# A change to a kernel

A Trainium2 kernel in raw Bass. Each change is traced through the code before it is run; then its result is given, and at the end why.

## The inputs

From the reference program:

~~~python
D_MODEL = 2048
BATCH = 1
SEQ = 256
DEPTH = 2
DEC_BATCH = 8
DEC_SEQ = 8
PAST_LEN = 2048
PAGE_SIZE = 128
N_EVEN = (DEPTH + 1) // 2
N_ODD = DEPTH // 2
ATTN_HEADS = 16
KV_HEADS = 4
HEAD_DIM = 64
GQA_GROUP = ATTN_HEADS // KV_HEADS
ATTN_WIDTH = ATTN_HEADS * HEAD_DIM
KV_WIDTH = KV_HEADS * HEAD_DIM
WINDOW = 128
HGRN_DK = 128
HGRN_DV = 128
HGRN_HEADS = (D_MODEL // 2) // HGRN_DK
HGRN_WIDTH = HGRN_HEADS * HGRN_DK
HGRN_VWIDTH = HGRN_HEADS * HGRN_DV
HGRN_CHUNK = 64
CONV_WIDTH = D_MODEL
CONV_K = 3
EVEN_IN = 2 * ATTN_WIDTH + 2 * KV_WIDTH + 2 * HGRN_WIDTH + 2 * HGRN_VWIDTH
EVEN_MIX = ATTN_WIDTH + HGRN_VWIDTH
ODD_IN = 4 * CONV_WIDTH
RMS_EPS = 1e-6
MASK_VALUE = -1e30
MIN_FORGET = 1e-20
kernel_name = 'hybrid_swa_hgrn2_shortconv_step'
_drawn_inputs = setup_inputs
def setup_inputs(seed: int = 0) -> dict:
    key = jax.random.key(seed)
    k = jax.random.split(key, 21)
    f32 = jnp.float32
    def nrm(kk, shape, scale):
        return jax.random.normal(kk, shape, f32) * scale
    return {
        'x_prompt': nrm(k[0], (BATCH, SEQ, D_MODEL), 1.0),
        'x_sample': nrm(k[1], (DEC_BATCH, DEC_SEQ, D_MODEL), 1.0),
        'cache_k': nrm(k[2], (N_EVEN, DEC_BATCH, WINDOW, KV_HEADS, HEAD_DIM), 1.0),
        'cache_v': nrm(k[3], (N_EVEN, DEC_BATCH, WINDOW, KV_HEADS, HEAD_DIM), 1.0),
        'state_hgrn': nrm(k[4], (N_EVEN, DEC_BATCH, HGRN_HEADS, HGRN_DK, HGRN_DV), 0.5),
        'state_conv': nrm(k[5], (N_ODD, DEC_BATCH, CONV_K - 1, CONV_WIDTH), 1.0),
        'c_prompt': nrm(k[6], (BATCH, D_MODEL), 1.0),
        'c_sample': nrm(k[7], (DEC_BATCH, D_MODEL), 1.0),
        'norm_w': 1.0 + nrm(k[8], (DEPTH, D_MODEL), 0.02),
        'ada_w': nrm(k[9], (DEPTH, D_MODEL, 3 * D_MODEL), 0.5 * D_MODEL ** -0.5),
        'ada_b': nrm(k[10], (DEPTH, 3 * D_MODEL), 0.02),
        'even_w_in': nrm(k[11], (N_EVEN, D_MODEL, EVEN_IN), D_MODEL ** -0.5),
        'even_w_out': nrm(k[12], (N_EVEN, EVEN_MIX, D_MODEL), EVEN_MIX ** -0.5),
        'q_norm_w': 1.0 + nrm(k[13], (N_EVEN, HEAD_DIM), 0.02),
        'k_norm_w': 1.0 + nrm(k[14], (N_EVEN, HEAD_DIM), 0.02),
        'attn_sinks': nrm(k[15], (N_EVEN, ATTN_HEADS), 0.5),
        'hgrn_lb_logits': nrm(k[16], (N_EVEN, HGRN_WIDTH), 0.5),
        'hgrn_norm_w': 1.0 + nrm(k[17], (N_EVEN, HGRN_DV), 0.02),
        'odd_w_in': nrm(k[18], (N_ODD, D_MODEL, ODD_IN), D_MODEL ** -0.5),
        'odd_conv_w': nrm(k[19], (N_ODD, CONV_K, CONV_WIDTH), CONV_K ** -0.5),
        'odd_w_out': nrm(k[20], (N_ODD, CONV_WIDTH, D_MODEL), CONV_WIDTH ** -0.5),
    }
def setup_inputs(seed=0):
    import zlib
    import numpy as np
    out = dict(_drawn_inputs(seed))
    spreads = {}
    factors = {'q_norm_w': 42.924, 'k_norm_w': 8.572, 'attn_sinks': 64.0, 'hgrn_norm_w': 24.144}
    for name, (base, spread) in spreads.items():
        noise = np.random.default_rng([zlib.crc32(name.encode()), seed]).standard_normal(out[name].shape)
        drawn = base * np.exp(spread * noise) if base else spread * noise
        out[name] = __import__('jax').numpy.asarray(drawn.astype(out[name].dtype))
    for name, factor in factors.items():
        out[name] = (out[name] * factor).astype(out[name].dtype)
    return out
~~~

## The kernel

This version passes the check below. Parts that the changes do not touch are left out, as marked.

~~~python
from contextlib import ExitStack
import concourse.bass as bass
from concourse import mybir
F32 = mybir.dt.float32
F32R = mybir.dt.float32r
ALU = mybir.AluOpType
ACT = mybir.ActivationFunctionType
AX = mybir.AxisListType
ds = bass.ds
P = 128
D = 2048
KC = D // P
SEQ, NB, NJ = 256, 8, 8
NS = NB * NJ
T = SEQ + NS
# ... lines 16 to 18 left out
HEADS, KVH, HD, WIN = 16, 4, 64, 128
HH, DK = 8, 128
EPS = 1e-6
# ... lines 22 to 24 left out
U_KV, U_Q, U_QB, U_F, U_I, U_ZA, U_ZB, U_OUT0, U_IN1, U_OUT1 = 0, 2, 6, 10, 14, 18, 22, 26, 34, 66
U_END = 74
C_Q, C_K, C_V, C_QB, C_S, C_KB, C_I, C_Z = 0, 8, 10, 12, 20, 28, 36, 44
C_END = 60
# ... lines 29 to 33 left out
class Steps:
    def __init__(self, eng, sem):
        self.eng, self.sem, self.n, self.reg, self.per = eng, sem, 0, None, 0
    def __call__(self, ins):
        ins.then_inc(self.sem, 1)
        self.n += 1
        return ins
    def settle(self):
        self.eng.wait_ge(self.sem, self.n if self.reg is None else self.reg * self.per + self.n)
# ... lines 43 to 48 left out
def hybrid_step_kernel(nc, a, o):
    ctx = ExitStack()
    def sem(name):
        return ctx.enter_context(nc.semaphore(name))
# ... lines 53 to 70 left out
    acts = sb("acts", [P, C_END, T])
    yh = sb("yh", [P, KC, T], F32R, o_acts + C_Y * T * 4)
    yl = sb("yl", [P, KC, T], F32R, o_acts + (C_Y + KC) * T * 4)
    ident = sb("ident", [P, P])
    ones = sb("ones", [P, P])
    blk = sb("blk", [P, P])
# ... lines 77 to 91 left out
    small = sb("small", [P, 32])
    lb = sb("lb", [P, 4, HH])
    stmp = sb("stmp", [P, 2 * NS])
    norm = sb("norm", [P, 1280])
    soft = sb("soft", [P, 1280])
# ... lines 97 to 104 left out
    qn, kn, hn = (vecs[:, V2 + 88 + n:V2 + 89 + n] for n in range(3))
    def cols(c0, n, w, rows=P):
        return acts[0:rows, c0:c0 + (n * w + T - 1) // T, :].rearrange("p c t -> p (c t)")[:, 0:n * w].rearrange(
            "p (n w) -> p n w", n=n)
    xnat = cols(0, 3, D)
    cnat = cols(20, 1, D, NSEQ)
    scnat = cols(28, 1, D, 2 * NB)
    vnat1 = cols(36, 1, P, 96)
    vnat2 = cols(37, 1, P, 91)
    m8 = cols(38, 1, WIN + NB * 72, NJ)
# ... lines 115 to 129 stand in the diff
    vn = scratch("vn", [P, 3, P], 2688)
    ken = scratch("ken", [P, 3, P], 3072)
    sctmp = scratch("sctmp", [P, 3, 448], 3456)
    stt_ = scratch("stt", [P, 3, 64], 4800)
    sst = scratch("sst", [P, 4, P], 4992)
    s0 = scratch("s0", [P, 2, NB, P], 5504)
    vz = scratch("vz", [NS, NB, P], 7552)
    osb = scratch("osb", [P, T], 8576)
    osq = scratch("osq", [P, T], 8896)
    fg = scratch("fg", [P, T], 9216)
    om = scratch("om", [P, 2, T], 9536)
    xspill = nc.dram_tensor("xspill", [P, KC * T], F32, kind="Internal").ap()
    bank = [ctx.enter_context(nc.psum_tensor(f"bank{n}", [P, 512], F32)) for n in range(4)]
    pproj = ctx.enter_context(nc.psum_tensor("pproj", [P, 4, 512], F32))
    s_wq = [sem(f"w_landed{n}") for n in range(4)]
    s_aq = [sem(f"ada_landed{n}") for n in range(4)]
    s_cst, s_vec, s_xin, s_cin, s_scin = (sem(x) for x in ("const_landed", "vec_landed", "x_landed", "c_landed", "sc_landed"))
    hi_ready, lo_ready, quarter_used = (sem(x) for x in ("hi_ready", "lo_ready", "quarter_used"))
    h_sq, xc_new, lb_exp = sem("squared"), sem("x1_written"), sem("lb_exp")
    hp_out = sem("prompt_state_stored")
    bank_free = [sem("bank_free0"), sem("bank_free1")]
    h_hi, h_ready, hb_ready = sem("h_hi"), sem("h_ready"), sem("hb_ready")
    ada_acc, ada_out, ada_sel, mod_done = (sem(x) for x in ("ada_acc", "ada_out", "ada_sel", "mod_done"))
    pool_s, dve_s, act_s = sem("pool_steps"), sem("dve_steps"), sem("act_steps")
    consts = sem("consts")
    s_tp, s_tpe = sem("start_transposed"), sem("start_evacuated")
    vecs_done = sem("vecs_done")
    csig, cond_done = sem("csig"), sem("cond_done")
    spilled, x1_loaded = sem("x_spilled"), sem("x_reloaded")
    ss_done, ss_sum, ms_ready, rs_ready = sem("ss_done"), sem("ss_summed"), sem("ms_ready"), sem("rs_ready")
    sqr = sem("sq_ready")
    xc_act = sem("xt_written")
# ... lines 162 to 168 stand in the diff
        sem(x) for x in ("hg_f", "hg_ln", "hg_diff", "hg_exp", "hg_weighted", "hg_vT", "hg_v", "hg_kT", "hg_k"))
    g_sc, g_st, g_u, g_s, g_o, g_osq, g_sum, g_ms, g_y, g_g, g_x = (
        sem(x) for x in ("hg_scores", "hg_masked", "hg_update", "hg_state", "hg_out", "hg_outsq", "hg_sum", "hg_mean",
                         "hg_rsqrt", "hg_gated", "hg_samples"))
    s0_in, hs_out, g_vz = [sem("s0_landed0"), sem("s0_landed1")], sem("state_stored"), sem("hg_vz")
    e_u, e_cs, e_cst, e_cso, cs_out = sem("u_ready"), sem("cin_ready"), sem("cs_transposed"), sem("cs_evac"), sem("cs_stored")
    e_z, e_y, e_yh = sem("z1_sigmoid"), sem("y_f32"), sem("y_hi")
    f_x, f_t, f_e, y_out = sem("x2_ready"), sem("x2_transposed"), sem("y_evac"), sem("y_stored")
    passthru = sem("cache_copied")
    def wview(w):
# ... lines 179 to 192 left out
    def loop(eng, n, body, *steps):
        if n == 1:
            body(0)
            return
        with eng.Fori(0, n) as i:
            for s, per in steps:
                s.enter(i, per)
            body(i)
        for s, _ in steps:
            s.leave(n)
# ... lines 203 to 218 left out
    def _(sp):
# ... lines 220 to 225 left out
        for n, name in ((0, "q_norm_w"), (1, "k_norm_w")):
            for half in range(2):
                sp.dma_start(vnat2[88 + n:89 + n, 0, 64 * half:64 * half + 64], a[name]).then_inc(s_vec, 16)
# ... lines 229 to 231 left out
        sp.dma_start(xnat[0:NS, 2, :], a["x_sample"].rearrange("b j d -> (b j) d")).then_inc(s_xin, 16)
        sp.dma_start(scnat[:, 0, :], a["state_conv"].rearrange("l b r d -> (l b r) d")).then_inc(s_scin, 16)
        def load_ada(G, col, layer, wait):
            for s in range(4):
                if wait:
                    sp.wait_ge(ada_acc, G)
                sp.dma_start(adaw[:, s], w_ada[layer][:, QK * s:QK * s + QK, ds(col, UC)]).then_inc(s_aq[s], 16)
        def load_unit(U, w, col, wait=True):
            for q in range(4):
                if wait:
                    sp.wait_ge(lo_ready, 4 * U + q - 3)
                sp.dma_start(raw[:, q], w[:, QK * q:QK * q + QK, ds(col, UC)]).then_inc(s_wq[q], 16)
# ... lines 244 to 246 left out
        for name, U0, n, w, col, _, G0 in phases:
            def body(i):
# ... lines 249 to 269 left out
    def _(pool):
        g = nc.gpsimd
        steps = Steps(pool, pool_s)
        def st(ins):
            steps(ins)
            steps.settle()
# ... lines 276 to 320 left out
        for n, (src, dst) in enumerate((("cache_k", "ck_s"), ("cache_v", "cv_s"))):
# ... lines 322 to 329 left out
        for n, (src, dp, dst) in enumerate(((knat, "ck_p", "ck_s"), (vnat, "cv_p", "cv_s"))):
# ... lines 331 to 364 left out
        for u in range(8):
# ... lines 366 to 369 left out
            pool.dma_start(o["y_s"].rearrange("b j d -> (b j) d")[:, c], ynat[0:NS, 2, c]).then_inc(y_out, 16)
# ... lines 371 to 378 left out
    def _(pe):
        mm, tr = nc.tensor.matmul, nc.tensor.transpose
        def unit(U, par, oph, opl, opset):
            b0 = 2 * par
            first = not isinstance(U, int) or U >= 2
            if first:
                if isinstance(U, int):
                    pe.wait_ge(bank_free[par], U // 2)
                else:
                    pe.wait_ge(bank_free[par], U[0])
# ... lines 389 to 425 left out
        tr(bank[1][:, 96:96 + 91], vnat2[:, 0, :], ident[0:91, 0:91]).then_inc(s_tp, 1)
# ... lines 427 to 430 left out
        mm(bank[3][:, 0:WIN], rep8[:], m8[:, 0, 0:WIN], start=True, stop=True).then_inc(s_tp, 1)
        pe.wait_ge(s_tpe, 4)
        mm(bank[3][:, 0:512], rep8[:], m8[:, 0, WIN:WIN + 512], start=True, stop=True).then_inc(s_tp, 1)
        pe.wait_ge(s_tpe, 5)
        pe.wait_ge(s_xin, 48)
        for c in range(KC):
            if c >= 2:
                pe.wait_ge(xc_act, c - 1)
            for t in range(3):
                r = P if t < 2 else NS
                last = tr(bank[2 + c % 2][:, t * P:t * P + r], xnat[0:r, t, c * P:c * P + P], ident[0:r, 0:r])
            last.then_inc(s_tp, 1)
        pe.wait_ge(cond_done, 1)
        ada_accumulate(0, True)
        ada_select(0, True)
        with pe.Fori(1, GA) as i:
            ada_accumulate(i)
            ada_select(i)
        def norm_sum(layer):
# ... lines 450 to 455 stand in the diff
                for p in range(2):
                    if G0 is not None:
                        ada_accumulate(G0 + 2 * i + p)
                    if isinstance(i, int):
                        unit(U0 + 2 * i + p, p, hh, hl, opset)
                    else:
# ... lines 462 to 501 stand in the diff
                        kc, rows = kv // 2, slice(64 * (kv % 2), 64 * (kv % 2) + 64)
                        qs = qs2[rows, kc, b, :, :].rearrange("p r j -> p (r j)")
                        out = ps[32 * kv:32 * kv + 32, 192 * e:192 * e + 192]
# ... lines 505 to 545 stand in the diff
        def hgrn_scores(h):
            hbuf = hbufs[h % 2]
            if h >= 1:
                pe.wait_ge(g_ksb, h)
            for t in range(3):
                r = P if t < 2 else NS
                last = tr(bank[3][0:r, t * P:t * P + P], acts[:, C_I + h, t * P:t * P + r], ident[:])
            last.then_inc(g_vt, 1)
            if h >= 1:
                pe.wait_ge(g_st, h)
            pe.wait_ge(g_w, h + 1)
# ... lines 557 to 567 left out
            mm(bank[2][0:64, 192:256], kk[:, SEQ:T], qq[:, SEQ:T], start=True, stop=True).then_inc(g_sc, 1)
# ... lines 569 to 575 left out
        for h in range(HH):
# ... lines 577 to 580 left out
            for half in range(2):
                rows = slice(64 * half, 64 * half + 64)
# ... lines 583 to 586 left out
                pe.wait_ge(g_u, 3 * h + half + 1)
# ... lines 588 to 602 left out
            for c in range(4):
                rows, t = slice(64 * (c % 2), 64 * (c % 2) + 64), c // 2
# ... lines 605 to 609 left out
                mm(out, vn[rows, t, :], stt_[rows, t, :], start=(c == 0), stop=True).then_inc(g_o, 1)
            pe.wait_ge(g_osq, h + 1)
            mm(pproj[:, 3, 0:T], ones[:], osq[:], start=True, stop=True).then_inc(g_sum, 1)
# ... lines 613 to 649 left out
    def _(act):
        A = nc.scalar.activation
        st = Steps(act, act_s)
        def split_hi(U, q):
# ... lines 654 to 656 left out
            A(wh[:, q], raw[:, q], ACT.Copy).then_inc(hi_ready, 1)
        def around(U, evac, last=False):
# ... lines 659 to 667 left out
        def ada_evac(G, first=False):
# ... lines 669 to 671 left out
            A(adas[:], bank[0][:, 0:UC], ACT.Copy).then_inc(ada_out, 1)
        act.wait_ge(s_tp, 1)
        A(soft[:, 0:KC * NSEQ], bank[0][:, 0:KC * NSEQ], ACT.Sigmoid).then_inc(csig, 1)
        act.wait_ge(s_tp, 2)
        A(vecs[:, 0:187], bank[1][:, 0:187], ACT.Copy).then_inc(vecs_done, 1)
        act.wait_ge(s_tp, 3)
        A(sct[:], bank[2][:, 0:256].rearrange("p (c r) -> p c r", c=KC), ACT.Copy).then_inc(s_tpe, 3)
        act.wait_ge(s_tp, 4)
        A(smask[:, 0:WIN], bank[3][:, 0:WIN], ACT.Copy).then_inc(s_tpe, 1)
        act.wait_ge(s_tp, 5)
        A(smask[:, WIN:WIN + 512], bank[3][:, 0:512], ACT.Copy).then_inc(s_tpe, 1)
        for c in range(KC):
            act.wait_ge(s_tp, 6 + c)
            ps = bank[2 + c % 2][:, 0:T]
            if c >= 2:
                act.wait_ge(sqr, c)
            A(xsq[:, c % 2, :], ps, ACT.Square).then_inc(h_sq, 1)
            A(acts[:, C_X0 + c, :], ps, ACT.Copy).then_inc(xc_act, 1)
# ... lines 690 to 693 left out
            split_hi(0, q)
        def rsqrt(out, in_):
            st(A(out, in_, ACT.Ln))
            st.settle()
            return A(out, out, ACT.Exp, scale=-0.5)
        def modulate(layer):
            act.wait_ge(ms_ready, layer + 1)
            rsqrt(rstd, hb[:, 0, :]).then_inc(rs_ready, 1)
            def body(i):
                for e in range(2):
# ... lines 704 to 709 stand in the diff
            def body(i):
                for p in range(2):
# ... lines 712 to 717 stand in the diff
                    def evac():
                        if name == "kv":
                            A(acts[:, C_K + 2 * p:C_K + 2 * p + 2, :], ps, ACT.Copy).then_inc(bank_free[p], 1)
                        elif name == "q":
                            store(C_Q)
                        elif name == "qb":
                            store(C_QB, float(DK) ** -0.5)
                        elif name == "i":
                            store(C_I)
                        elif name == "f":
                            A(acts[:, ds(C_S + 4 * i + 2 * p, 2), :], ps, ACT.Sigmoid)
                            A(acts[:, ds(C_KB + 4 * i + 2 * p, 2), :], ps, ACT.Sigmoid, scale=-1.0)\
                                .then_inc(bank_free[p], 1)
# ... lines 731 to 777 stand in the diff
            act.wait_ge(g_f, h + 1)
            A(fg[:], fg[:], ACT.Ln, scale=16.0).then_inc(g_ln, 1)
        def decays(h):
            act.wait_ge(g_d, h + 1)
            A(hbufs[h % 2][:], hbufs[h % 2][:], ACT.Exp).then_inc(g_e, 1)
        def rows_of_v(h):
            act.wait_ge(g_vt, h + 1)
            if h >= 1:
                act.wait_ge(g_vz, h)
            A(vn[:, 0:2, :], bank[3][:, 0:256].rearrange("p (t k) -> p t k", t=2), ACT.Copy)
            A(vn[0:NS, 2, :], bank[3][0:NS, 256:384], ACT.Copy).then_inc(g_vsb, 1)
        def rows_of_k(h):
            act.wait_ge(g_kt, h + 1)
            A(ken[:, 0:2, :], bank[3][:, 0:256].rearrange("p (t k) -> p t k", t=2), ACT.Copy)
            A(ken[0:NS, 2, :], bank[3][0:NS, 256:384], ACT.Copy).then_inc(g_ksb, 1)
# ... lines 793 to 797 left out
        for h in range(HH):
# ... lines 799 to 802 left out
            A(osq[:], pproj[:, 3, 0:T], ACT.Square).then_inc(g_osq, 1)
# ... lines 804 to 806 left out
            rsqrt(om[:, 1, :], om[:, 0, :]).then_inc(g_y, 1)
# ... lines 808 to 814 left out
        for c in range(KC):
            A(hh[:, c, :], acts[:, C_Z + c, :], ACT.Copy).then_inc(h_hi, 1)
        def out0(i):
            for p in range(2):
                U = U_OUT0 + 2 * i + p
                def evac():
                    act.wait_ge(xc_new, 2 * i + p + 1)
                    A(hb, acts[:, ds(C_X1 + 4 * i + 2 * p, 2), :], ACT.Square).then_inc(h_sq, 1)
# ... lines 823 to 825 left out
        def in1(i):
            ada_evac(40 + i)
            for k in range(4):
                U = U_IN1 + 4 * i + k
                ps = pproj[:, 2 * (k % 2):2 * (k % 2) + 2, 0:T]
                def evac():
                    if k == 0:
                        act.wait_ge(bank_free[1], U_IN1 // 2 + 2 * i - 1)
                        A(u_sb, ps, ACT.Copy).then_inc(e_u, 1)
                    elif k == 3:
                        act.wait_ge(h_ready, 1 + 3 * KC + 2 * i)
                        A(sz, ps, ACT.Sigmoid).then_inc(e_z, 1)
                around(U, evac)
                if k == 3:
                    for m in range(2):
                        act.wait_ge(e_y, 2 * i + m + 1)
                        A(yh[:, ds(2 * i + m, 1), :], gc[:, m:m + 1, :], ACT.Copy).then_inc(e_yh, 1)
        loop(act, 8, in1)
        for jb in range(8):
            act.wait_ge(e_cst, jb + 1)
            A(soft_cs[0:2, jb * UC:jb * UC + UC], bank[2][0:2, 0:UC], ACT.Copy)
            A(soft_cs[32:48, jb * UC:jb * UC + UC], bank[3][0:16, 0:UC], ACT.Copy).then_inc(e_cso, 1)
# ... lines 848 to 859 left out
    def _(dve):
        V = nc.vector
        st = Steps(dve, dve_s)
        tt, tsc, stt = V.tensor_tensor, V.tensor_scalar, V.scalar_tensor_tensor
        def split_lo(U, q):
            dve.wait_ge(hi_ready, 4 * U + q + 1)
            tt(wl[:, q], raw[:, q], wh[:, q].bitcast(F32), ALU.subtract).then_inc(lo_ready, 1)
        def around(U, evac, last=False):
# ... lines 868 to 877 left out
        def mod_out(G):
            dve.wait_ge(ada_sel, G + 1)
            tt(mods[:, ds(2 * G, 2), :], bank[1][:, 0:2 * NSEQ].rearrange("p (m s) -> p m s", m=2),
               adab[:, ds(2 * G, 2)][:, :, None].to_broadcast([P, 2, NSEQ]), ALU.add).then_inc(mod_done, 1)
        def seqs(ap):
            return ap.rearrange("p (b j) -> p b j", j=NJ)
        dve.wait_ge(csig, 1)
        dve.wait_ge(consts, 1)
        tt(cond[:, :, 0:NSEQ], bank[0][:, 0:KC * NSEQ].rearrange("p (c s) -> p c s", c=KC),
           soft[:, 0:KC * NSEQ].rearrange("p (c s) -> p c s", c=KC), ALU.mult).then_inc(cond_done, 1)
# ... lines 888 to 890 left out
        V.memset(small[:, 27:28], 0.0).then_inc(lb_exp, 1)
        V.memset(ssq, 0.0).then_inc(sqr, 1)
        for c in range(KC):
            dve.wait_ge(h_sq, c + 1)
            dve.wait_ge(sqr, c + 1)
            tt(ssq, ssq, xsq[:, c % 2, :], ALU.add).then_inc(sqr, 1)
        dve.wait_ge(sqr, KC + 1)
        V.memset(small[:, 26:27], 0.0).then_inc(ss_done, 1)
# ... lines 899 to 903 left out
        def newton(y, m, t):
            st(tt(t, y, y, ALU.mult))
            st.settle()
            st(stt(t, t, -0.5, m, ALU.mult, ALU.mult))
            st.settle()
            return stt(y, t, 1.5, y, ALU.add, ALU.mult)
        def modulate(layer, cx):
            dve.wait_ge(ss_sum, layer + 1)
            tsc(hb[:, 0, :], bank[2][:, 0:T], 1.0 / D, EPS, ALU.mult, ALU.add).then_inc(ms_ready, 1)
# ... lines 913 to 919 left out
            if layer == 0:
                V.memset(small[:, 28:29], 0.0).then_inc(h_ready, 1)
            def body(i):
                dve.wait_ge(h_ready, 1 + KC * 2 * layer + 2 * i)
                for e in range(2):
# ... lines 925 to 930 left out
                    st.settle()
                    st(tt(seqs(h[:, SEQ:T]), seqs(h[:, SEQ:T]), s1c[:, 1:NSEQ][:, :, None].to_broadcast([P, NB, NJ]),
                          ALU.mult))
                    st.settle()
                    tsc(h[:, 0:SEQ], h[:, 0:SEQ], s1c[:, 0:1], sh[:, 0:1], ALU.mult, ALU.add)
                    tt(seqs(h[:, SEQ:T]), seqs(h[:, SEQ:T]), sh[:, 1:NSEQ][:, :, None].to_broadcast([P, NB, NJ]),
                       ALU.add).then_inc(hb_ready, 1)
                for e in range(2):
                    dve.wait_ge(h_hi, KC * 2 * layer + 2 * i + e + 1)
                    c = 2 * i + e
# ... lines 941 to 946 stand in the diff
                for p in range(2):
                    U = U0 + 2 * i + p
                    evac = None
                    if name in ("za", "zb"):
                        def evac():
                            dve.wait_ge(z_sig, U - U_ZA + 1)
# ... lines 953 to 992 stand in the diff
                st(stt(pj, ps[:, 0:384], HD ** -0.5, pmask[:], ALU.mult, ALU.add))
            else:
                b = 2 * (j - HEADS)
                pv, psv = pj.rearrange("p (e k) -> p e k", e=2), ps[:, 0:384].rearrange("p (e k) -> p e k", e=2)
                st(stt(pv[:, :, 0:WIN], psv[:, :, 0:WIN], HD ** -0.5,
                       smask[:, 0:WIN][:, None, :].to_broadcast([P, 2, WIN]), ALU.mult, ALU.add))
                st(stt(pv[:, :, WIN:192], psv[:, :, WIN:192], HD ** -0.5,
                       smask[:, WIN + NS * b:WIN + NS * b + 2 * NS].rearrange("p (e k) -> p e k", e=2), ALU.mult, ALU.add))
            st.settle()
            V.reduce_max(nm[:, 6:7], pj[:, 0:c], AX.X)
# ... lines 1003 to 1042 stand in the diff
        st(V.reciprocal(lb[:, 2, :], lb[:, 1, :]))
        st.settle()
        st(tt(lb[:, 1, :], lb[:, 1, :], lb[:, 2, :], ALU.mult))
        st.settle()
        st(tt(lb[:, 2, :], lb[:, 1, :], lb[:, 1, :], ALU.subtract))
        st.settle()
        st(tsc(lb[:, 3, :], lb[:, 2, :], -1.0, 1.0, ALU.mult, ALU.add))
        st.settle()
        SPANS = ((0, SEQ, LEVELS), (NL * SEQ, NS, LEVELS[3:]))
        def forget(h):
            sg, kk = acts[:, C_S + h, :], acts[:, C_KB + h, :]
# ... lines 1054 to 1057 left out
            tsc(fg[:], fg[:], 1e-20, None, ALU.max).then_inc(g_f, 1)
# ... lines 1059 to 1080 left out
        def weighted(h):
# ... lines 1082 to 1094 left out
            tt(kd, kd, kk, ALU.mult).then_inc(g_w, 1)
# ... lines 1096 to 1105 left out
        def states(h):
# ... lines 1107 to 1110 left out
            V.tensor_copy(sst[:, 0, :], pproj[:, 0, 0:P]).then_inc(g_s, 1)
            for c in range(1, 4):
                dve.wait_ge(g_s, 4 * h + c)
                stt(sst[:, c, :], sst[:, c - 1, :], b[:, 64 * c + 63:64 * c + 64], pproj[:, 0, c * P:c * P + P],
                    ALU.mult, ALU.add).then_inc(g_s, 1)
# ... lines 1116 to 1125 left out
        def mean_square(h):
            dve.wait_ge(g_sum, h + 1)
            tsc(om[:, 0, :], pproj[:, 3, 0:T], 1.0 / DK, EPS, ALU.mult, ALU.add).then_inc(g_ms, 1)
# ... lines 1129 to 1157 left out
        def residual(i, p, gate, out_sem):
            for m in range(2):
# ... lines 1160 to 1162 left out
                ps = pproj[:, 2 * p + m, 0:T]
# ... lines 1164 to 1173 left out
        def out0(i):
            for p in range(2):
                def evac():
                    residual(i, p, 32, xc_new)
                    dve.wait_ge(h_sq, KC + 2 * i + p + 1)
                    for m in range(2):
                        st(tt(ssq, ssq, hb[:, m, :], ALU.add))
                        st.settle()
# ... lines 1182 to 1186 left out
        def in1(i):
            for k in range(4):
                U = U_IN1 + 4 * i + k
                ps = pproj[:, 2 * (k % 2):2 * (k % 2) + 2, 0:T]
                def evac():
                    if k == 0:
                        dve.wait_ge(e_u, i + 1)
                        V.memset(small[:, 28:29], 0.0).then_inc(bank_free[0], 1)
                        for m in range(2):
                            V.tensor_copy(cin[:, m, 258:338].rearrange("p (b c) -> p b c", c=10)[:, :, 0:2],
                                          sct[:, ds(2 * i + m, 1), :].rearrange("p c (b r) -> p (c b) r", r=2))
                    elif k == 1:
                        tt(cin[:, :, 2:258], ps[:, :, 0:SEQ], u_sb[:, :, 0:SEQ], ALU.mult)
                        for m in range(2):
                            cs = cin[:, m, 258:338].rearrange("p (b c) -> p b c", c=10)
                            last = tt(cs[:, :, 2:10], seqs(ps[:, m, SEQ:T]), seqs(u_sb[:, m, SEQ:T]), ALU.mult)
                        st(last)
                        st.settle()
                        V.memset(small[:, 28:29], 0.0).then_inc(bank_free[1], 1)
                        for m in range(2):
                            cs = cin[:, m, 258:338].rearrange("p (b c) -> p b c", c=10)
                            cl = cslast[:, ds(2 * i + m, 1), :].rearrange("p c s -> p (c s)")
                            V.tensor_copy(cl[:, 0:2], cin[:, m, 256:258])
                            V.tensor_copy(cl[:, 2:18].rearrange("p (b r) -> p b r", r=2), cs[:, :, 8:10]).then_inc(e_cs, 1)
                        for tap in range(3):
                            for m in range(2):
                                w = cw[:, tap, ds(2 * i + m, 1)]
                                x = cin[:, m, tap:tap + 336]
                                if tap == 0:
                                    st(tsc(cv[:, m, :], x, w, None, ALU.mult))
                                else:
                                    st(stt(cv[:, m, :], x, w, cv[:, m, :], ALU.mult, ALU.add))
                            st.settle()
                    elif k == 2:
                        for m in range(2):
                            tt(gc[:, m, 0:SEQ], ps[:, m, 0:SEQ], cv[:, m, 0:SEQ], ALU.mult)
                            cs = cv[:, m, 256:336].rearrange("p (b c) -> p b c", c=10)
                            last = tt(seqs(gc[:, m, SEQ:T]), seqs(ps[:, m, SEQ:T]), cs[:, :, 2:10], ALU.mult)
                        st(last)
                        st.settle()
                        V.memset(small[:, 28:29], 0.0).then_inc(bank_free[0], 1)
                    else:
                        dve.wait_ge(e_z, i + 1)
                        st(tt(sz, sz, ps, ALU.mult))
                        st.settle()
                        V.memset(small[:, 28:29], 0.0).then_inc(bank_free[1], 1)
                        for m in range(2):
                            tt(gc[:, m, :], gc[:, m, :], sz[:, m, :], ALU.mult).then_inc(e_y, 1)
# ... lines 1235 to 1270 left out
~~~

## The check

Each version is built for the chip and then run in the instruction-level simulator with its race detector on. The run must end, and the outputs must be finite and agree with the reference within bounds. A version can fail by a data race, a semaphore race, a deadlock, NaN or inf, wrong values, a read of memory that it has not written, or a refusal by the build. The simulator fills memory that was never written with NaN and refuses most reads of bytes that still belong to an earlier tile.

## Change 1, to the kernel above

~~~diff
--- before.py
+++ after.py
@@ -115,15 +115,15 @@
     xsq = cols(41, 2, T)
     def scratch(name, shape, off):
         return sb(name, shape, F32, o_h + 4 * off)
-    q2 = scratch("q2", [P, 2, 4, SEQ], 0)
+    p4 = scratch("p4", [P, 4, 384], 0)
     qs2 = scratch("qs2", [P, 2, NB, 4, NJ], 2048)
     knat = scratch("knat", [P, 3, 256], 2560)
     vnat = scratch("vnat", [P, 3, 256], 3328)
     vc = scratch("vc", [P, NB, 256], 4096)
     kct = scratch("kct", [P, NB, 2, P], 6144)
     ckn = scratch("ckn", [P, NB, 256], 8192)
-    p2 = soft[:, 0:768].rearrange("p (a k) -> p a k", a=2)
-    pt = soft[:, 768:1280]
+    pt2 = soft[:, 0:1024].rearrange("p (a k) -> p a k", a=2)
+    ksw = norm[:, 0:2 * T].rearrange("p (c t) -> p c t", c=2)
     HB = NL * SEQ + 3 * NS + 2 * T
     hbufs = [scratch("hbuf0", [P, HB], 0), sb("hbuf1", [P, HB], F32, o_acts)]
     qebs = [scratch("qeb0", [P, T], HB), sb("qeb1", [P, T], F32, o_acts + 4 * HB)]
@@ -162,7 +162,8 @@
     z_sig = sem("z_sigmoid")
     cache_in, kv_out = sem("caches_landed"), sem("kv_stored")
     n_sq, n_sum, n_ms, n_y, n_q = (sem(x) for x in ("qk_squared", "qk_summed", "qk_mean", "qk_rsqrt", "qk_normed"))
-    t_ps, t_sb = sem("kv_transposed"), sem("kv_evacuated")
+    t_ps, t_sb, k_sw, j_rs = sem("kv_transposed"), sem("kv_evacuated"), sem("k_exchanged"), sem("job_scale")
+    q_st, c_ps, c_sb = sem("sample_queries"), sem("cached_k_transposed"), sem("cached_k_ready")
     j_sc, j_max, j_exp, j_p, j_pt, j_ptsb, j_o, j_g = (
         sem(x) for x in ("job_scores", "job_max", "job_exp", "job_probs", "job_pT", "job_pT_sb", "job_out", "job_gated"))
     g_f, g_ln, g_d, g_e, g_w, g_vt, g_vsb, g_kt, g_ksb = (
@@ -450,6 +451,13 @@
             pe.wait_ge(ss_done, layer + 1)
             pe.wait_ge(xc_act, KC)
             mm(bank[2][:, 0:T], ones[:], ssq, start=True, stop=True).then_inc(ss_sum, 1)
+        def head_sums(s):
+            pe.wait_ge(n_sq, s + 1)
+            if not (isinstance(s, int) and s == 0):
+                pe.wait_ge(n_ms, s)
+            for m in range(2):
+                last = mm(bank[2 + m][:, 0:T], blk[:], soft[:, m * T:m * T + T], start=True, stop=True)
+            last.then_inc(n_sum, 1)
         norm_sum(0)
         for name, U0, n, w, col, opset, G0 in phases:
             def body(i):
@@ -462,40 +470,32 @@
                         unit((i + U0 // 2, i * 2 + U0 + p), p, hh, hl, opset)
                     if G0 is not None:
                         ada_select(G0 + 2 * i + p)
+                    if name == "qb":
+                        head_sums(2 * i + p + 1)
             loop(pe, n, body)
+            if name == "q":
+                head_sums(0)
+        sc_ps = [bank[2], bank[3], pproj[:, 0, :]]
+        pt_ps = [bank[0], pproj[:, 2, :]]
+        o_ps = [bank[1], pproj[:, 3, :]]
+        pe.wait_ge(bank_free[0], U_OUT0 // 2)
+        pe.wait_ge(bank_free[1], U_OUT0 // 2)
         pe.wait_ge(mod_done, 40)
-        for s in range(5):
-            pe.wait_ge(n_sq, s + 1)
-            for m in range(2):
-                last = mm(bank[m][:, 0:T], blk[:], soft[:, m * T:m * T + T], start=True, stop=True)
-            last.then_inc(n_sum, 1)
         pe.wait_ge(n_q, 5)
-        for t in range(3):
-            r = P if t < 2 else NS
-            for kc in range(2):
-                tr(bank[2][0:r, kc * P:kc * P + P], acts[:, C_K + kc, t * P:t * P + r], ident[:])
-                last = tr(bank[3][0:r, kc * P:kc * P + P], acts[:, C_V + kc, t * P:t * P + r], ident[:])
-            last.then_inc(t_ps, 1)
-            pe.wait_ge(t_sb, t + 1)
-        pe.wait_ge(cache_in, 32)
-        for g in range(4):
-            if g >= 2:
-                pe.wait_ge(t_sb, 3 + g - 1)
-            for k in range(4):
-                b, kc = 2 * g + k // 2, k % 2
-                last = tr(bank[2 + g % 2][:, k * P:k * P + P], ckn[:, b, kc * P:kc * P + P], ident[:])
-            last.then_inc(t_ps, 1)
-        pe.wait_ge(t_sb, 7)
+        pe.wait_ge(k_sw, 1)
         def scores(j):
-            if j >= 2:
-                pe.wait_ge(j_max, j - 1)
-            ps = bank[2 + j % 2]
+            if j >= 3:
+                pe.wait_ge(j_max, j - 2)
+            ps = sc_ps[j % 3]
             if j < HEADS:
-                kv, r = j // 4, j % 4
-                kc, rows = kv // 2, slice(64 * (kv % 2), 64 * (kv % 2) + 64)
-                mm(ps[:, 0:128], q2[rows, kc, r, 0:128], acts[rows, C_K + kc, 0:128], start=True, stop=True)
-                last = mm(ps[:, 128:384], q2[rows, kc, r, 128:256], acts[rows, C_K + kc, 0:256], start=True, stop=True)
+                kv, rows = j // 4, slice(64 * (j % 2), 64 * (j % 2) + 64)
+                q = acts[rows, C_Q + j // 2, :]
+                k = acts[rows, C_K + kv // 2, :] if kv % 2 == j % 2 else ksw[rows, kv // 2, :]
+                mm(ps[:, 0:128], q[:, 0:128], k[:, 0:128], start=True, stop=True)
+                last = mm(ps[:, 128:384], q[:, 128:256], k[:, 0:256], start=True, stop=True)
             else:
+                pe.wait_ge(c_sb, j - HEADS + 1)
+                pe.wait_ge(q_st, 1)
                 for e in range(2):
                     b = 2 * (j - HEADS) + e
                     for kv in range(KVH):
@@ -505,41 +505,68 @@
                         mm(out[:, 0:WIN], qs, kct[rows, b, kc, :], start=True, stop=True)
                         last = mm(out[:, WIN:192], qs, acts[rows, C_K + kc, SEQ:T], start=True, stop=True)
             last.then_inc(j_sc, 1)
-        scores(0)
-        scores(1)
-        for j in range(20):
+        def probs_t(j):
             pe.wait_ge(j_p, j + 1)
-            pj = p2[:, j % 2, :]
+            if j >= 2:
+                pe.wait_ge(j_ptsb, j - 1)
+            pj, ps = p4[:, j % 4, :], pt_ps[j % 2]
             if j < HEADS:
                 for k in range(3):
-                    last = tr(bank[0][:, k * P:k * P + P], pj[:, k * P:k * P + P], ident[:])
+                    last = tr(ps[:, k * P:k * P + P], pj[:, k * P:k * P + P], ident[:])
             else:
                 for e in range(2):
-                    tr(bank[0][:, e * P:e * P + P], pj[:, 192 * e:192 * e + WIN], ident[:])
-                    last = tr(bank[0][0:NS, 256 + e * P:256 + e * P + P], pj[:, 192 * e + WIN:192 * e + 192], ident[:])
+                    tr(ps[:, e * P:e * P + P], pj[:, 192 * e:192 * e + WIN], ident[:])
+                    last = tr(ps[0:NS, 256 + e * P:256 + e * P + P], pj[:, 192 * e + WIN:192 * e + 192], ident[:])
             last.then_inc(j_pt, 1)
+        def outputs(j):
             pe.wait_ge(j_ptsb, j + 1)
-            if j >= 1:
-                pe.wait_ge(j_g, j)
+            if j >= 2:
+                pe.wait_ge(j_g, j - 1)
+            pt, ps = pt2[:, j % 2, :], o_ps[j % 2]
             if j < HEADS:
                 kv = j // 4
                 rows = slice(64 * (j % 2), 64 * (j % 2) + 64)
                 vs = slice(64 * kv, 64 * kv + 64)
-                mm(bank[1][rows, 0:128], vnat[:, 0, vs], pt[:, 0:128], start=True, stop=True)
-                mm(bank[1][rows, 128:256], vnat[:, 0, vs], pt[:, 128:256], start=True, stop=False)
-                last = mm(bank[1][rows, 128:256], vnat[:, 1, vs], pt[:, 256:384], start=False, stop=True)
+                mm(ps[rows, 0:128], vnat[:, 0, vs], pt[:, 0:128], start=True, stop=True)
+                mm(ps[rows, 128:256], vnat[:, 0, vs], pt[:, 128:256], start=True, stop=False)
+                last = mm(ps[rows, 128:256], vnat[:, 1, vs], pt[:, 256:384], start=False, stop=True)
             else:
                 for e in range(2):
                     b = 2 * (j - HEADS) + e
                     for kv in range(KVH):
                         vs = slice(64 * kv, 64 * kv + 64)
-                        out = bank[1][0:64, P * e + 32 * kv:P * e + 32 * kv + 32]
+                        out = ps[0:64, P * e + 32 * kv:P * e + 32 * kv + 32]
                         mm(out, vc[:, b, vs], pt[:, e * P + 32 * kv:e * P + 32 * kv + 32], start=True, stop=False)
                         last = mm(out, vnat[0:NS, 2, vs], pt[0:NS, 256 + e * P + 32 * kv:256 + e * P + 32 * kv + 32],
                                   start=False, stop=True)
             last.then_inc(j_o, 1)
-            if j + 2 < 20:
-                scores(j + 2)
+        def cached_keys(g):
+            if g == 0:
+                pe.wait_ge(cache_in, 32)
+            else:
+                pe.wait_ge(c_sb, g)
+            for k in range(4):
+                b, kc = 2 * g + k // 2, k % 2
+                last = tr(pproj[:, 1, k * P:k * P + P], ckn[:, b, kc * P:kc * P + P], ident[:])
+            last.then_inc(c_ps, 1)
+        for j in range(3):
+            scores(j)
+        for t, ps in enumerate((bank[0], bank[1], pproj[:, 3, :])):
+            r = P if t < 2 else NS
+            for kc in range(2):
+                tr(ps[0:r, kc * P:kc * P + P], acts[:, C_K + kc, t * P:t * P + r], ident[:])
+                last = tr(ps[0:r, 256 + kc * P:256 + kc * P + P], acts[:, C_V + kc, t * P:t * P + r], ident[:])
+            last.then_inc(t_ps, 1)
+        pe.wait_ge(t_sb, 3)
+        for j in range(20):
+            probs_t(j)
+            if 4 <= j < 8:
+                cached_keys(j - 4)
+            if j + 3 < 20:
+                scores(j + 3)
+            if j >= 1:
+                outputs(j - 1)
+        outputs(19)
         pe.wait_ge(j_g, 20)
         pe.wait_ge(bank_free[0], U_OUT0 // 2)
         pe.wait_ge(bank_free[1], U_OUT0 // 2)
@@ -704,6 +731,14 @@
                     act.wait_ge(hb_ready, KC * layer + 2 * i + e + 1)
                     A(hh[:, ds(2 * i + e, 1), :], hb[:, e:e + 1, :], ACT.Copy).then_inc(h_hi, 1)
             loop(act, KC // 2, body)
+        def head_squares(x, s):
+            if not (isinstance(s, int) and s == 0):
+                act.wait_ge(n_q, s)
+            A(soft[:, 0:2 * T].rearrange("p (m t) -> p m t", m=2), x, ACT.Square).then_inc(n_sq, 1)
+        def head_rsqrt(s):
+            act.wait_ge(n_ms, s + 1)
+            act_y = soft[:, 2 * T:4 * T]
+            rsqrt(act_y, soft[:, 0:2 * T]).then_inc(n_y, 1)
         nc.scalar.preload_act_table_set("natural_log_exp_and_others")
         modulate(0)
         for name, U0, n, w, col, opset, G0 in phases:
@@ -712,6 +747,8 @@
                     U = U0 + 2 * i + p
                     if G0 is not None:
                         ada_evac(G0 + 2 * i + p)
+                    if name == "qb":
+                        head_squares(acts[:, ds(C_Q + 4 * i + 2 * p, 2), :], 2 * i + p + 1)
                     ps = pproj[:, 2 * p:2 * p + 2, 0:T]
                     def store(c, scale=1.0):
                         A(acts[:, ds(c + 4 * i + 2 * p, 2), :], ps, ACT.Copy, scale=scale).then_inc(bank_free[p], 1)
@@ -731,47 +768,61 @@
                         else:
                             act.wait_ge(bank_free[1 - p], i + U0 // 2 + p)
                             A(hb, ps, ACT.Sigmoid).then_inc(z_sig, 1)
+                        if name == "qb":
+                            head_rsqrt(2 * i + p + 1)
                     around(U, evac)
-            loop(act, n, body)
+            if name == "kv":
+                loop(act, n, body)
+                head_squares(acts[:, C_K:C_K + 2, :], 0)
+            else:
+                loop(act, n, body)
+            if name == "q":
+                head_rsqrt(0)
         nc.scalar.preload_act_table_set("natural_log_exp_and_others")
         act.wait_ge(lb_exp, 1)
         A(lb[:, 1, :], lb[:, 0, :], ACT.Exp).then_inc(lb_exp, 1)
-        for s in range(5):
-            if s >= 1:
-                act.wait_ge(n_q, s)
-            A(soft[:, 0:2 * T].rearrange("p (m t) -> p m t", m=2), acts[:, 2 * s:2 * s + 2, :], ACT.Square)\
-                .then_inc(n_sq, 1)
-            act.wait_ge(n_ms, s + 1)
-            rsqrt(soft[:, 2 * T:4 * T], soft[:, 0:2 * T]).then_inc(n_y, 1)
-        for t in range(3):
-            r = P if t < 2 else NS
-            act.wait_ge(t_ps, t + 1)
-            A(knat[0:r, t, :], bank[2][0:r, 0:256], ACT.Copy)
-            A(vnat[0:r, t, :], bank[3][0:r, 0:256], ACT.Copy).then_inc(t_sb, 1)
-        for g in range(4):
-            act.wait_ge(t_ps, 4 + g)
-            A(kct[:, 2 * g:2 * g + 2, :, :], bank[2 + g % 2][:, :].rearrange("p (b c s) -> p b c s", b=2, c=2), ACT.Copy)\
-                .then_inc(t_sb, 1)
+        act.wait_ge(k_sw, 1)
         def exps(j):
             act.wait_ge(j_max, j + 1)
             c = 128 if j < HEADS else 192
-            pj = p2[:, j % 2, :]
-            nm = small[:, 8 * (j % 2):8 * (j % 2) + 8]
+            pj = p4[:, j % 4, :]
+            nm = stmp[:, 8 * (j % 4):8 * (j % 4) + 8]
             sk = sinkp[:, j:j + 1] if j < HEADS else sinks[:, 0:1]
             A(pj[:, 0:c], pj[:, 0:c], ACT.Exp, bias=nm[:, 0:1], accum_out=nm[:, 2:3])
             A(pj[:, c:384], pj[:, c:384], ACT.Exp, bias=nm[:, 1:2], accum_out=nm[:, 3:4])
             A(nm[:, 4:6], nm[:, 0:2], ACT.Exp, bias=sk).then_inc(j_exp, 1)
+        def scaled(j):
+            act.wait_ge(j_rs, j + 1)
+            c = 128 if j < HEADS else 192
+            pj = p4[:, j % 4, :]
+            nm = stmp[:, 8 * (j % 4):8 * (j % 4) + 8]
+            A(pj[:, 0:c], pj[:, 0:c], ACT.Copy, scale=nm[:, 4:5])
+            A(pj[:, c:384], pj[:, c:384], ACT.Copy, scale=nm[:, 5:6]).then_inc(j_p, 1)
+        for t, ps in enumerate((bank[0], bank[1], pproj[:, 3, :])):
+            r = P if t < 2 else NS
+            act.wait_ge(t_ps, t + 1)
+            A(knat[0:r, t, :], ps[0:r, 0:256], ACT.Copy)
+            A(vnat[0:r, t, :], ps[0:r, 256:512], ACT.Copy).then_inc(t_sb, 1)
         act.wait_ge(s_cst, 48)
         exps(0)
         for j in range(20):
+            scaled(j)
             if j + 1 < 20:
                 exps(j + 1)
             act.wait_ge(j_pt, j + 1)
+            if j >= 2:
+                act.wait_ge(j_o, j - 1)
+            pt, ps = pt2[:, j % 2, :], (bank[0], pproj[:, 2, :])[j % 2]
             if j < HEADS:
-                A(pt[:, 0:384], bank[0][:, 0:384], ACT.Copy).then_inc(j_ptsb, 1)
+                A(pt[:, 0:384], ps[:, 0:384], ACT.Copy).then_inc(j_ptsb, 1)
             else:
-                A(pt[:, 0:256], bank[0][:, 0:256], ACT.Copy)
-                A(pt[0:NS, 256:512], bank[0][0:NS, 256:512], ACT.Copy).then_inc(j_ptsb, 1)
+                A(pt[:, 0:256], ps[:, 0:256], ACT.Copy)
+                A(pt[0:NS, 256:512], ps[0:NS, 256:512], ACT.Copy).then_inc(j_ptsb, 1)
+            if 4 <= j < 8:
+                g = j - 4
+                act.wait_ge(c_ps, g + 1)
+                A(kct[:, 2 * g:2 * g + 2, :, :], pproj[:, 1, :].rearrange("p (b c s) -> p b c s", b=2, c=2), ACT.Copy)\
+                    .then_inc(c_sb, 1)
         act.wait_ge(j_g, 20)
         act.wait_ge(kv_out, 16 * 18)
         def log_f(h):
@@ -941,6 +992,16 @@
                     tt(hl[:, ds(c, 1), :], hb[:, e:e + 1, :], hh[:, ds(c, 1), :].bitcast(F32), ALU.subtract)\
                         .then_inc(h_ready, 1)
             loop(dve, KC // 2, body, (st, 4))
+        def head_norm(s, x, w):
+            dve.wait_ge(n_sum, s + 1)
+            for m in range(2):
+                last = tsc(soft[:, m * T:m * T + T], bank[2 + m][:, 0:T], 1.0 / HD, EPS, ALU.mult, ALU.add)
+            last.then_inc(n_ms, 1)
+            dve.wait_ge(n_y, s + 1)
+            y = soft[:, 2 * T:4 * T]
+            st(newton(y, soft[:, 0:2 * T], norm[:, 2 * T:4 * T]))
+            st.settle()
+            stt(x, x, w, y.rearrange("p (m t) -> p m t", m=2), ALU.mult, ALU.mult).then_inc(n_q, 1)
         modulate(0, C_X0)
         for name, U0, n, w, col, opset, G0 in phases:
             def body(i):
@@ -953,40 +1014,36 @@
                             dve.wait_ge(spilled, 16)
                             tt(acts[:, ds(C_Z + 2 * (U0 - U_ZA) + 4 * i + 2 * p, 2), :], pproj[:, 2 * p:2 * p + 2, 0:T],
                                hb, ALU.mult).then_inc(bank_free[p], 1)
+                    if name == "qb":
+                        def evac():
+                            head_norm(2 * i + p + 1, acts[:, ds(C_Q + 4 * i + 2 * p, 2), :], qn)
                     around(U, evac)
                     if G0 is not None:
                         mod_out(G0 + 2 * i + p)
-            loop(dve, n, body)
-        for s in range(5):
-            dve.wait_ge(n_sum, s + 1)
-            m2 = soft[:, 0:2 * T].rearrange("p (m t) -> p m t", m=2)
-            y2 = soft[:, 2 * T:4 * T].rearrange("p (m t) -> p m t", m=2)
-            for m in range(2):
-                last = tsc(m2[:, m, :], bank[m][:, 0:T], 1.0 / HD, EPS, ALU.mult, ALU.add)
-            last.then_inc(n_ms, 1)
-            dve.wait_ge(n_y, s + 1)
-            st(newton(soft[:, 2 * T:4 * T], soft[:, 0:2 * T], norm[:, 0:2 * T]))
-            st.settle()
-            if s == 4:
-                stt(acts[:, C_K:C_K + 2, :], acts[:, C_K:C_K + 2, :], kn, y2, ALU.mult, ALU.mult).then_inc(n_q, 1)
+            if name == "qb":
+                loop(dve, n, body, (st, 6))
             else:
-                for m in range(2):
-                    for half in range(2):
-                        head = 2 * (2 * s + m) + half
-                        kv, r = head // 4, head % 4
-                        src, dst = slice(64 * half, 64 * half + 64), slice(64 * (kv % 2), 64 * (kv % 2) + 64)
-                        x = acts[src, C_Q + 2 * s + m, :]
-                        stt(q2[dst, kv // 2, r, :], x[:, 0:SEQ], qn[src], y2[src, m, 0:SEQ], ALU.mult, ALU.mult)
-                        last = stt(qs2[dst, kv // 2, :, r, :], seqs(x[:, SEQ:T]), qn[src], seqs(y2[src, m, SEQ:T]),
-                                   ALU.mult, ALU.mult)
-                last.then_inc(n_q, 1)
+                loop(dve, n, body)
+            if name == "q":
+                head_norm(0, acts[:, C_K:C_K + 2, :], kn)
+        dve.wait_ge(n_q, 5)
+        V.tensor_copy(ksw[0:64], acts[64:128, C_K:C_K + 2, :])
+        V.tensor_copy(ksw[64:128], acts[0:64, C_K:C_K + 2, :]).then_inc(k_sw, 1)
+        def sample_queries():
+            for kv in range(KVH):
+                for half in range(2):
+                    src, dst = slice(64 * half, 64 * half + 64), slice(64 * (kv % 2), 64 * (kv % 2) + 64)
+                    for c in range(2):
+                        last = V.tensor_copy(qs2[dst, kv // 2, :, 2 * c + half, :],
+                                             seqs(acts[src, C_Q + 2 * kv + c, SEQ:T]))
+            last.then_inc(q_st, 1)
         def smax(j):
             dve.wait_ge(j_sc, j + 1)
-            if j >= 2:
-                dve.wait_ge(j_pt, j - 1)
-            pj = p2[:, j % 2, :]
-            ps = bank[2 + j % 2]
-            nm = small[:, 8 * (j % 2):8 * (j % 2) + 8]
+            if j >= 4:
+                dve.wait_ge(j_pt, j - 3)
+            pj = p4[:, j % 4, :]
+            ps = (bank[2], bank[3], pproj[:, 0, :])[j % 3]
+            nm = stmp[:, 8 * (j % 4):8 * (j % 4) + 8]
             c = 128 if j < HEADS else 192
             sk = sinkp[:, j:j + 1] if j < HEADS else sinks[:, 0:1]
             if j < HEADS:
@@ -1003,40 +1060,38 @@
             st(V.reduce_max(nm[:, 7:8], pj[:, c:384], AX.X))
             st.settle()
             tsc(nm[:, 0:2], nm[:, 6:8], sk, -1.0, ALU.max, ALU.mult).then_inc(j_max, 1)
-        def probs(j):
+        def denominators(j):
             dve.wait_ge(j_exp, j + 1)
-            c = 128 if j < HEADS else 192
-            pj = p2[:, j % 2, :]
-            nm = small[:, 8 * (j % 2):8 * (j % 2) + 8]
+            nm = stmp[:, 8 * (j % 4):8 * (j % 4) + 8]
             st(tt(nm[:, 2:4], nm[:, 2:4], nm[:, 4:6], ALU.add))
             st.settle()
-            st(V.reciprocal(nm[:, 4:6], nm[:, 2:4]))
-            st.settle()
-            tsc(pj[:, 0:c], pj[:, 0:c], nm[:, 4:5], None, ALU.mult)
-            tsc(pj[:, c:384], pj[:, c:384], nm[:, 5:6], None, ALU.mult).then_inc(j_p, 1)
+            V.reciprocal(nm[:, 4:6], nm[:, 2:4]).then_inc(j_rs, 1)
         def gate_a(j):
             dve.wait_ge(j_o, j + 1)
+            ps = (bank[1], pproj[:, 3, :])[j % 2]
             if j < HEADS:
                 rows = slice(64 * (j % 2), 64 * (j % 2) + 64)
                 z = acts[rows, C_Z + j // 2, 0:SEQ]
-                tt(z, bank[1][rows, 0:SEQ], z, ALU.mult).then_inc(j_g, 1)
+                tt(z, ps[rows, 0:SEQ], z, ALU.mult).then_inc(j_g, 1)
             else:
                 for e in range(2):
                     b = 2 * (j - HEADS) + e
                     for r in range(2):
-                        v = bank[1][0:64, P * e:P * e + P].rearrange("p (c r j) -> p c r j", r=2, j=NJ)[:, :, r, :]
+                        v = ps[0:64, P * e:P * e + P].rearrange("p (c r j) -> p c r j", r=2, j=NJ)[:, :, r, :]
                         z = acts[64 * r:64 * r + 64, C_Z:C_Z + 8, SEQ + NJ * b:SEQ + NJ * b + NJ]
                         last = tt(z, v, z, ALU.mult)
                 last.then_inc(j_g, 1)
         dve.wait_ge(s_cst, 48)
-        dve.wait_ge(t_ps, 3)
         smax(0)
+        smax(1)
+        sample_queries()
         for j in range(20):
-            if j + 1 < 20:
-                smax(j + 1)
-            probs(j)
-            if j >= 1:
-                gate_a(j - 1)
+            denominators(j)
+            if j + 2 < 20:
+                smax(j + 2)
+            if j >= 2:
+                gate_a(j - 2)
+        gate_a(18)
         gate_a(19)
         dve.wait_ge(kv_out, 16 * 18)
         dve.wait_ge(lb_exp, 2)
~~~

### Trace

1. Hunks in order.
- Buffers: `q2` is replaced by `p4` [P,4,384] at scratch 0. `pt2` is `soft[:, 0:1024]` and `ksw` is `norm[:, 0:2 * T]`.
- Semaphores: `k_sw`, `j_rs`, `q_st`, `c_ps` and `c_sb` are added.
- PE: `head_sums(s)` on banks 2 and 3 runs after the q loop and inside the qb loop. Scores rotate over bank 2, bank 3 and pproj 0. Probability transposes use bank 0 and pproj 2, outputs use bank 1 and pproj 3, and cached keys use pproj 1.
- ACT: `head_squares` and `head_rsqrt` enter the phases. `scaled(j)` takes over the scaling of the probabilities, and the evacuations change banks.
- DVE: `head_norm` enters the phases with `(st, 6)` for qb. `ksw`, `sample_queries`, `denominators` and a lagged `gate_a` are added. `nm` moves to `stmp`.

2. Spaces. `p4` takes floats 0 to 1535 of the scratch, below `qs2` at 2048. `pt2` ends at 1024 of 1280 in `soft`. `ksw` is 640 floats of `norm`, and the newton temporary is 640 to 1279, so they are disjoint. `nm` reaches 8*3+8 = 32 of the 128 floats in `stmp`. All of these fit.

3. Trip counts. q covers units 2 to 5 and qb units 6 to 9, two per body, so n = 2 for each. `loop` runs `body(0)` in Python only when n == 1; otherwise the body is emitted once under `eng.Fori(0, n)`. With s = 2i+p+1, `n_sq`, `n_sum`, `n_ms`, `n_y` and `n_q` each count 1 for K and reach 5 after qb. `pe.wait_ge(n_q, 5)` agrees.

4. Can the four engines block each other in qb? For s=1, ACT issues `head_squares` after `n_q` 1, which DVE gives in `head_norm(0)` after the q loop. PE does its unit, the select, then `head_sums(1)` with `n_sq` 2 and `n_ms` 1. DVE takes `n_sum` 2 and gives `n_ms` 2, ACT's `head_rsqrt` gives `n_y` 2, and DVE gives `n_q` 2. No cycle appears in the printed lines. The bodies of `around` are left out.

5. DVE's step counter in the qb loop. `head_norm` calls `st` twice in `newton` and once around it, so 3 per unit and 6 per body. `loop(dve, n, body, (st, 6))` matches, and `settle` waits for `self.reg * self.per + self.n`. That side is consistent on both trips.

6. What is ACT's counter in the same loop? `head_rsqrt` calls `rsqrt`, which does `st(A(out, in_, ACT.Ln))`, `st.settle()`, then `A(out, out, ACT.Exp, scale=-0.5)`. That is one step per unit and two per body. The ACT loop for qb falls into `else: loop(act, n, body)` and carries no `(st, 2)`. So `reg` stays None and `settle` emits a constant wait.

7. Numbers. Let act_s be k before qb; modulate and `head_rsqrt(0)` lie outside any loop, so Python's count is also k. The traced body waits for k+1 at p=0 and k+2 at p=1.
- Trip i=0: Ln takes act_s to k+1 and the wait for k+1 holds Exp back. The second Ln gives k+2 and its wait is right.
- Trip i=1, p=0: act_s is already k+2, so the wait for k+1 is met at once. Exp on `soft[:, 2T:4T]` may start before Ln has written those bytes.
- Trip i=1, p=1: the wait for k+2 is met by old increments too, with act_s at least k+2.

8. Does something else order that Ln before that Exp? They are adjacent on ACT, and no other wait stands between them. `n_ms` is waited for before Ln and `n_y` comes from Exp. The Trainium skill's Vector-engine page reports that same-engine order does not make a read after a write safe, and names a ScalarE accumulator output used as the next op's scale as read stale; a semaphore is the ordering. Nothing orders write and read here: a read-after-write race on 640 columns per partition.

9. Aftermath. No `leave` is called for `st` on ACT, so Python holds k+2 while the semaphore holds k+4. Each later `rsqrt`, such as the HGRN `rsqrt(om[:, 1, :], om[:, 0, :])`, waits for a value already passed. The loss of ordering continues there.

10. K squares. ACT's copy of unit 0 writes C_K and C_K+1, and `head_squares(acts[:, C_K:C_K + 2, :], 0)` reads them after unit 1 without a printed self-wait. Whether ACT's `around` observes that copy's completion lies in left-out lines, so this stays open and does not carry the verdict.

11. Attention rotation. Scores j=3 rewrite bank 2 after `j_max` 1, given once DVE has finished reading bank 2 for job 0. smax(4) rewrites slot 0 after `j_pt` 1, and PE's transposes were the last readers of that slot. The ACT copy for j=2 rewrites `pt2` slot 0 after `j_o` 1. PE outputs j=2 rewrite bank 1 after `j_g` 1. After the loop over j, `gate_a(18)` and `gate_a(19)` bring `j_g` to 20. These counts close.

12. First evacuations. K/V transposes go to bank 0, bank 1 and pproj 3, and `t_sb` 3 precedes `probs_t(0)` and the outputs. `cached_keys(0)` waits for `cache_in`; the later ones wait for `c_sb` g; scores 16 to 19 wait for `c_sb` 1 to 4, produced at j = 4 to 7. PE issues scores(16) at j=13, so no stall is circular. Pool's waits on `t_sb` are left out; its total has fallen from 7 to 3, and nothing printed shows a wait above 3.

13. Operand legality. `scaled` reads and writes SBUF on ACT with [P,1] scales. The `ksw` copies cross partition halves with one SBUF input each, and `n_q` 5 settles their source. PE reads `ksw` after `k_sw` 1. No refusal follows.

14. Weighing. The missing step registration on ACT's qb loop is reached on the second trip on every schedule, before attention starts. The wait is present but satisfied by the previous trip's increments, leaving Exp unordered against the Ln whose output it reads. The detector is expected to report that as a data race. The stale wait could instead be labelled a semaphore fault, less likely because the conflicting accesses are in plain sight. The forecast is failure by a data race in `soft`.

Verdict before the run: it fails with a data race (chance of passing: 5 in 100).

### Result

The version failed with a data race.

~~~text
RaceCondition: Single-core race (core 0)
READ(soft_80) without proper synchronization with prior op WRITE(soft_80) which is Activation instruction #137, but this READ is only synchronized with Activation instructions through #135.
Prior Instruction I-6469 : ACT Activation wait:S[qk_mean]>=R[Activation_tmp_6466] out=[dt.float32@soft_80_set+640:[[1280, 128], [1, 640]]] in=[dt.float32@soft_80_set:[[1280, 128], [1, 640]], 0, 1, 0] func=ActivationFunctionType.Ln  update:S[act_steps]++1
Current Instruction I-6471 : ACT Activation wait:S[act_steps]>=3 out=[dt.float32@soft_80_set+640:[[1280, 128], [1, 640]]] in=[dt.float32@soft_80_set+640:[[1280, 128], [1, 640]], 0, -0.5, 0] func=ActivationFunctionType.Exp  update:S[qk_rsqrt]++1
~~~

## Trying a fix

Steps 6 and 7 found it. The stale `S[act_steps]>=3` is their k+1 with k = 2; the Ln of `I-6469` is instruction #137, while the Exp of `I-6471` is ordered only through #135. The ACT loop for `qb` lacks `(st, 2)`.

~~~diff
--- before.py
+++ after.py
@@ -776,5 +776,5 @@
                 head_squares(acts[:, C_K:C_K + 2, :], 0)
             else:
-                loop(act, n, body)
+                loop(act, n, body, *(((st, 2),) if name == "qb" else ()))
             if name == "q":
                 head_rsqrt(0)
~~~

With two steps per body, the waits become 3 and 4 on the first trip and 5 and 6 on the second, so each Exp follows its own Ln. Leaving the loop should also correct the count for later `rsqrt` calls. DVE already registers 6 for its 3 steps per unit. The remaining risk is a second fault in attention, which the failing run never reached, or in Pool's left-out waits; the printed counts there close. Chance of passing: 80 in 100.

The patched version passed the check.

The pass bears out the cause: with two steps registered, each trip's waits are its own and no race is reported, though the patched version was not run on a chip. The patch cures the fault and adds only the order that `rsqrt` asks for; the change itself is kept whole. The forecast's waits of 5 and 6 and the corrected count after the loop rest on `enter` and `leave`, whose bodies are left out. Its doubt about Pool's left-out waits did not show in the run.

## Why change 1 failed

The code's `Steps` arithmetic decides the case: in a runtime loop, where a counter rises on every trip and a wait is to cover an increment of its own trip, the value waited for must rise with the trip. Before the change these `rsqrt` calls stood in `for s in range(5)`, which Python unrolls, so each constant was fresh.

The Vector-engine page reports stale same-engine reads after writes on trn2 where no semaphore stood between the two instructions, and names one ScalarE case, an accumulator output used as the next instruction's scale. That is not this pair of Ln and Exp, so whether a chip would read stale values here is not shown; the failing version was run in the simulator only.

The trace in hindsight. The forecast was right. Steps 6 and 7 decided it, and both hold. Step 9's k+2 against k+4 is 4 against 6.

Step 3's trip count was inferred, since `phases` is left out. Step 4 rested on the unseen body of `around`, and step 12 on Pool's unseen waits on `t_sb`. Step 10 left the K squares open. Those lines keep their order in the patched version, and no race was reported there, which settles it for the simulator only. The same holds for the attention counts of steps 11 and 12.

To carry over. When code with a counted self-wait moves into a runtime loop, check on each engine separately that its counter is registered with that loop at the number of steps one body makes. Then run the second trip by hand and see whether the wait can be met by the first trip's increments.
